# A change to a kernel

A Trainium2 kernel in raw Bass. Each change is traced through the code before it is run; then its result is given, and at the end why.

## The inputs

From the reference program:

~~~python
D_MODEL = 1024
BATCH = 1
SEQ = 1024
DEPTH = 1
CTX_LEN = 256
GRID_W = 64
D_MIX = D_MODEL
D_GMLP = D_MIX // 2
G_A = 4
GA_DIM = D_GMLP // G_A
CHUNK_A = 2 * GRID_W
D_MLSTM = D_MIX - D_GMLP
H_B = 4
HV = D_MLSTM // H_B
HK = HV // 2
D_QK = H_B * HK
CONV_W = 3
CHUNK_B = 128
N_GATES = 4 * H_B
D_IN = 2 * D_GMLP + 2 * D_QK + 2 * D_MLSTM + N_GATES
D_FF = 4 * D_MODEL
ALPHA = (2 * DEPTH) ** 0.25
BETA = (8 * DEPTH) ** -0.25
LN_EPS = 1e-5
_first_inputs = first_inputs
_narrow_inputs = first_inputs
DEPTH_2 = 2
HEAD_DIM = 64
ROT_DIM = HEAD_DIM // 4
ROPE_THETA = 500000.0
BLOCK = 128
NORM_EPS = 1e-6
RWKV_HEADS = 6
RWKV_WIDTH = RWKV_HEADS * HEAD_DIM
DECAY_RANK = 64
ICL_RANK = 64
GN_EPS = 64e-5
DECAY_SCALE = math.exp(-0.5)
DSA_HEADS = 4
DSA_WIDTH = DSA_HEADS * HEAD_DIM
IDX_HEADS = 8
IDX_DIM = 32
IDX_ROT_DIM = IDX_DIM // 4
DSA_TOPK = 256
DIL_WINDOWS = (128, 512, 2048)
DIL_RATES = (1, 4, 16)
DIL_GROUPS = 3
DIL_HEADS_PER_GROUP = 2
PLE_DIM = 256
def setup_inputs(seed=0):
    out = dict(first_inputs(seed))
    for name, value in second_inputs(seed + 1).items():
        if name != "x":
            out[name + "_2"] = value
    return out
def setup_inputs(seed=0):
    import zlib
    import numpy as np
    out = dict(_drawn_inputs(seed))
    spreads = {}
    factors = {'norm_g_2': 8.0,
     'rwkv_w_up_2': 200.0,
     'rwkv_a0_2': 8.0,
     'rwkv_a_up_2': 4.734,
     'rwkv_k_k_2': 200.0,
     'rwkv_k_a_2': 8.0,
     'rwkv_r_k_2': 5.496,
     'rwkv_ln_g_2': 200.0,
     'rwkv_ln_b_2': 200.0,
     'ple_norm_g_2': 200.0,
     'p_2': 57.995,
     'rwkv_w0_2': 39.774,
     'ple_w_gate_2': 64.0,
     'ple_w_proj_2': 58.278}
    for name, (base, spread) in spreads.items():
        noise = np.random.default_rng([zlib.crc32(name.encode()), seed]).standard_normal(out[name].shape)
        drawn = base * np.exp(spread * noise) if base else spread * noise
        out[name] = __import__('jax').numpy.asarray(drawn.astype(out[name].dtype))
    for name, factor in factors.items():
        out[name] = (out[name] * factor).astype(out[name].dtype)
    return out
~~~

## The kernel

This version passes the check below. Parts that the changes do not touch are left out, as marked.

~~~python
from collections import Counter
from contextlib import ExitStack
import math
import numpy as np
from itertools import chain, islice
import concourse.bass as bass
from concourse import mybir
F32 = mybir.dt.float32
U8 = mybir.dt.uint8
BF16 = mybir.dt.bfloat16
ALU = mybir.AluOpType
ACT = mybir.ActivationFunctionType
X = mybir.AxisListType.X
P = 128
D = 1024
KC = D // P
SEQ = 1024
CTX = 256
NT = SEQ // P
NTC = CTX // P
DMA = 16
COL = 512
D_IN = 2576
H_B, HK, HV = 4, 64, 128
G_A, GA = 4, 128
# ... lines 26 to 28 left out
VA = HV + 1
# ... lines 30 to 33 left out
START = 0
# ... lines 35 to 60 left out
    def sb(self, name, shape, dt=F32):
        return self.stack.enter_context(self.nc.sbuf_tensor(f"{self.name}_{name}", shape, dt))
    def ps(self, name, shape, dt=F32):
        return self.stack.enter_context(self.nc.psum_tensor(f"{self.name}_{name}", shape, dt))
    def sem(self, name):
        s = self.numbers.enter_context(self.nc.semaphore(f"{self.name}_{name}"))
        self.sems.append(s)
        return s
# ... lines 69 to 85 left out
        self.eng, self.sem, self.base, self.k, self.n = eng, sem, trip * per_trip, 0, per_trip
# ... lines 87 to 107 left out
def zin_weights(sp, A, W, c):
    w = 256 if c in (0, 2) else COL
    w_v = A["w_in"][0].rearrange("(k p) n -> p k n", p=P)
    sp.dma_start(W["wt"][c % 2][:, :, 0:w], w_v[:, :, ZIN_CHUNKS[c]:ZIN_CHUNKS[c] + w]).then_inc(W["w_in"][c % 2], DMA)
    if c == 0:
        sp.dma_start(W["wt"][0][:, :, 256:272], w_v[:, :, 2560:2576]).then_inc(W["w_in"][0], DMA)
def front(nc, A, hT, hC, W):
    NA, NCH, G = NT + NTC, 4, 4
# ... lines 116 to 286 left out
def mlstm_in(nc, A, S, hT, hC, WO):
    NJ, NA = 2 * H_B, NT + NTC
    W = SEQ + CTX + 1
# ... lines 290 to 292 left out
    CHUNKS = ZIN_CHUNKS
# ... lines 294 to 304 left out
    with Phase(nc, "zin") as ph:
# ... lines 306 to 340 left out
        with ph.block() as block:
            @block.sync
            def _(sp):
                def keep(j):
# ... lines 345 to 351 left out
                    for to, hs, cs in ((n, slice(0, 2), slice(0, 4)), (back(n), slice(2, 4), slice(4, 8))):
# ... lines 353 to 367 left out
                sp.dma_start(S["z2"][0:1, :].rearrange("o (a b) -> (o a) b", a=8), zero[:, :]).then_inc(z2_zero, DMA)
                for r, (c, n) in enumerate(ROUNDS):
# ... lines 370 to 372 left out
                    if r - 1 in ADA_AT:
# ... lines 374 to 378 left out
                        if i + 1 == N_ADA:
                            for j in range(2):
                                sp.wait_ge(row_kept[j], START + N_ADA // 2 * DMA)
                            for q in range(2):
                                sp.dma_start(WO["out"][:, q, :, :], A["w_out"][0][:, q * COL:(q + 1) * COL].rearrange("(k p) n -> p k n", p=P)).then_inc(WO["loaded"], DMA)
                            sp.dma_start(WO["gate"][:, :], rows_to_all(S["mod"][0, 2 * D:3 * D])).then_inc(WO["loaded"], DMA)
# ... lines 385 to 398 left out
            def _(gp):
                gp.wait_ge(WO["loaded"], START + 3 * DMA)
# ... lines 401 to 405 left out
            def _(pe):
# ... lines 407 to 458 left out
                def second(j):
# ... lines 460 to 467 left out
                    for h in range(H_B):
                        b = 64 * (h % 2)
                        out = px[:, (h // 2) * P:(h // 2 + 1) * P] if b else pa[:, 2, (h // 2) * P:(h // 2 + 1) * P]
                        at = slice(off(n), off(n) + P)
# ... lines 472 to 584 left out
            def _(dve):
# ... lines 586 to 590 left out
                def conv(q):
# ... lines 592 to 594 left out
                    s(dve.tensor_scalar(y, x[:, 1:W + 1], cw[:, 1, b:b + 1], None, ALU.mult))
                    s(dve.scalar_tensor_tensor(y, x[:, 0:W], cw[:, 0, b:b + 1], y, ALU.mult, ALU.add))
                    dve.scalar_tensor_tensor(y, x[:, 2:W + 2], cw[:, 2, b:b + 1], y, ALU.mult, ALU.add).then_inc(convd, 1)
# ... lines 598 to 663 left out
                for c in (0, CTX + 1, W + 1):
# ... lines 665 to 717 left out
    at = ROW_LAT + MID_ORDER[n] * P
    sp.dma_start(M["uv"][n % 3], S["z1"][at:at + P, 0:1024].rearrange("p (a n) -> p a n", a=2)).then_inc(M["z_in"][n % 3], DMA)
def mid_load_o(sp, S, M, n):
    at = ROW_LAT + MID_ORDER[n] * P
# ... lines 722 to 1015 left out
def mid(nc, A, S, ph, W, M, F, hT, Z):
    row = lambda q: S["mod"][0, q * D:(q + 1) * D]
    NG = G_A
    ident, wsT, bs, rows, big, scale, shift, H, const_in = (M[n] for n in "ident wsT bs rows big scale shift H const_in".split())
    w_out, w_ready = W["out"], W["ready"]
# ... lines 1021 to 1033 left out
        ph.sem(n) for n in "gstep mstep dstep scale_ready mixed_ready y_ready".split())
# ... lines 1035 to 1037 left out
    group = lambda q: slice(q * P, (q + 1) * P)
    def turn_index(kind, n):
# ... lines 1040 to 1045 left out
        return order.index((kind, n))
    with ph.block() as block:
# ... lines 1048 to 1098 left out
        def _(dve):
# ... lines 1100 to 1121 left out
            def residual(n):
# ... lines 1123 to 1127 left out
                for c in range(2):
                    at = slice(c * COL, (c + 1) * COL)
# ... lines 1130 to 1161 left out
            def token_sums():
# ... lines 1163 to 1165 left out
                lo, hi, q = slice(0, KC // 2), slice(KC // 2, KC), 2 * P
# ... lines 1167 to 1240 left out
        def _(pe):
            def mix(n):
# ... lines 1243 to 1245 left out
                for q in range(NG):
# ... lines 1247 to 1284 left out
    Z["bk"] = Z["held"].enter_context(nc.psum_tensor(name, [P, 8, COL], F32))
    return Z["bk"]
def mlp(nc, A, S, F, hT, Z):
# ... lines 1288 to 1292 left out
    group = lambda q: slice(q * P, (q + 1) * P)
# ... lines 1294 to 1298 left out
    first_of = lambda kind, half, pair=0: rounds.index((kind, half, pair, 0))
# ... lines 1300 to 1303 left out
    with Phase(nc, "mlp") as ph:
# ... lines 1305 to 1317 left out
        bk = hold_banks(nc, Z, "mlp_bk")
# ... lines 1319 to 1327 left out
        LAST = slice((NT - 1) * P, NT * P)
        w2 = A["w2"][0].rearrange("(f p) n -> p f n", p=P)
        N_CONST = 6
        LO, HI = slice(0, KC // 2), slice(KC // 2, KC)
        tok = lambda half, j: slice((2 * half + j) * QT, (2 * half + j + 1) * QT)
# ... lines 1333 to 1348 left out
        with ph.block() as block:
            @block.sync
            def _(sp):
# ... lines 1352 to 1378 left out
                for i in range(2, NR // 2):
# ... lines 1380 to 1385 left out
                    if i in stores:
                        g = stores.index(i)
# ... lines 1388 to 1404 left out
            def _(dve):
# ... lines 1406 to 1454 left out
                def combine_up(n):
                    u = up_index(n)
                    b26, b74 = bk[:, 4 * (u % 2), :], bk[:, 4 * (u % 2) + 2, :]
                    t1, t2 = slice(0, QT), slice(QT, 2 * QT)
# ... lines 1459 to 1475 left out
                def combine_pass(g):
                    lo, hi = slice(0, COL), slice(COL, D)
# ... lines 1478 to 1748 left out
            def _(pe):
# ... lines 1750 to 1753 left out
                def up(n):
# ... lines 1755 to 1761 left out
                    c1, c2 = slice(0, QT), slice(QT, 2 * QT)
# ... lines 1763 to 1884 left out
def first_block(nc, A, S, hT, Z):
    with Phase(nc, "first") as fp:
        W = {"out": carve(Z["room"], 0, [2, KC, COL]), "gate": Z["room"][:, 8 * D:9 * D], "loaded": fp.sem("w_loaded"), "ready": fp.sem("w_ready"),
             "scond": carve(Z["room"], 9 * D, [KC, 32]), "sel": fp.sb("sel", [P, 2])}
        W["w_in"] = [fp.sem(f"zin_w{j}") for j in range(2)]
        F = {"big": fp.sb("big", [P, KC * COL]), "scale": fp.sb("scale", [P, KC]), "shift": fp.sb("shift", [P, KC])}
        wt1 = carve(F["big"], 0, [KC, COL])
        with nc.sbuf_tensor("hC", [P, KC, CTX], F32) as hC, nc.sbuf_tensor("zin_wt0", [P, KC, COL], F32) as wt0:
            W["wt"] = [wt0, wt1]
            front(nc, A, hT, hC, W)
            mlstm_in(nc, A, S, hT, hC, W)
        F["last"] = fp.sb("last", [P, 2 * H_B * VA])
        with Phase(nc, "mid") as ph:
            M = mid_buffers(ph, F)
            mlstm_chain(nc, A, S, M, F, hT, wt1)
            mid(nc, A, S, ph, W, M, F, hT, Z)
        mlp(nc, A, S, F, hT, Z)
def scratch(nc):
    shapes = {"mod": (2, 6 * D), "z1": (ROWS_Z1, D_IN), "num": (10, P, 8, VA), "own": (10, P, 4, VA), "qT": (10, P, 2, P),
              "sc": (10, P, 4, 8), "t1": (SEQ, D), "xa": (SEQ, D), "x": (SEQ, D)}
    return {k: nc.dram_tensor(f"s_{k}", s, F32, kind="Internal").ap() for k, s in shapes.items()}
# ... lines 1906 to 1922 left out
HD = 64
# ... lines 1924 to 1926 left out
RW = 384
RWH = RW // HD
# ... lines 1929 to 1932 left out
IN2 = DIL0 + 4 * 384
# ... lines 1934 to 1938 left out
def heads(ap, n=RWH):
# ... lines 1940 to 1942 left out
    V, at = {}, 0
# ... lines 1944 to 1955 left out
def rwkv_spare(spare):
    V, at = {}, 0
    for n, shape in (("la", [2, RW]), ("k2", [2, RW]), ("bb", [2, RW]), ("t1", [RW]), ("f", [6, RW]), ("fn", [RW]), ("x4", [4, RW]), ("wdT", [P]),
                     ("yo", [4, RW + RWH])):
# ... lines 1960 to 1962 left out
class Opening:
    NAMES = "wd_turned wdT_ready lowrank pre halved sig cums cums_out ex_ready fn_ready f_ready x4_ready r6_ready step".split()
    def __init__(self, ph, L, hT, V, low, high):
        self.sem = {n: ph.sem(n) for n in self.NAMES}
        self.L, self.V, self.low, self.high = L, V, low, high
        self.zc, self.kk = rwkv_buffers(hT)
# ... lines 1969 to 2010 left out
    def vector(self, dve):
        s, V = self.sem, self.V
        la, k2, bb, t1, f, fn, x4, yo = (self.spare[n] for n in ("la", "k2", "bb", "t1", "f", "fn", "x4", "yo"))
        rows, kk0 = V["rows"], self.kk[:, 0, :]
# ... lines 2015 to 2044 left out
        dve.tensor_reduce(yo[:, 0, RW:RW + RWH], heads(t1[:, :]), X, ALU.add).then_inc(s["r6_ready"], 1)
# ... lines 2046 to 2053 left out
def rwkv_rows(sp, S, hT, in_, m):
    zc, kk = rwkv_buffers(hT)
    sp.dma_start(zc[:, m % 4, :], S["z2"][m * P + 1:(m + 1) * P + 1, 0:RW_IN]).then_inc(in_[m % 4], DMA)
    sp.dma_start(kk[:, m % 4, :], S["kk"][m * P:(m + 1) * P, :]).then_inc(in_[m % 4], DMA)
def rwkv(nc, A, S, l, hT, Z, L, W, ph):
    NG = 3
    LV = 5
    with ph:
# ... lines 2062 to 2065 left out
        zc, kk = rwkv_buffers(hT)
# ... lines 2067 to 2069 left out
        xT = ph.sb("xT", [P, NG, 4, P])
        mT = ph.sb("mT", [P, 2, RWH, 4, HD])
        Tb = ph.sb("Tb", [P, 2, NG, 2, 2, HD])
        PS = ph.sb("PS", [P, RWH, HD])
# ... lines 2074 to 2080 stand in the diff
        rope_step, rope_gstep = ph.sem("rope_step"), ph.sem("rope_gstep")
        names = ("ext_ready turned xT_ready scores masked TT_first T_turned p_made p_out t_made t_out "
                 "dv_made dv_ready uw_made uw_ready last_made tr_ready r2_ready S_made S_ready y_read zeroed").split()
        (ext_ready, turned, xT_ready, scores, masked, TT_first, T_turned, p_made, p_out, t_made, t_out,
# ... lines 2085 to 2088 left out
        K = NG * LV
        pairs = lambda ap: ap.rearrange("p (m t) -> p m t", t=P)
        half = lambda c: (slice(64 * c, 64 * c + 64), slice(64 * (1 - c), 64 * (1 - c) + 64))
        col = lambda h: slice(h * HD, (h + 1) * HD)
        part = lambda m, q: zc[:, m % 4, q * RW:(q + 1) * RW]
        blocks = lambda ap: ap.rearrange("p (m t) -> p m t", t=HD)
        both = (slice(0, 64), slice(64, 128))
        T_of = lambda n, h, pr: Tb[pr, n % 2, h // 2, 0, h % 2, :]
        TT_of = lambda n, h, pr: Tb[pr, n % 2, h // 2, 1, h % 2, :]
        with ph.block() as block:
            @block.sync
            def _(sp):
                def load(m):
                    sp.wait_ge(last_made, START + m - 3)
                    sp.wait_ge(ext_ready, START + m - 3)
                    rwkv_rows(sp, S, hT, in_, m)
                def store(n):
# ... lines 2106 to 2111 stand in the diff
                sp.dma_start(W["proj"][:, :, :], A["ple_w_proj_2"][l].rearrange("(k p) n -> p k n", p=P)).then_inc(W["loaded"][2], DMA)
# ... lines 2113 to 2124 stand in the diff
                    b, c = m % 2, m % 3
                    if m >= 3:
                        gp.wait_ge(last_made, START + m - 2)
# ... lines 2128 to 2133 left out
                    gp.tensor_tensor(wv[:, c, :, HD:P], heads(kk[:, m % 4, :]), heads(f[:, 3, :]), ALU.mult)
                    gp.tensor_tensor(heads(dg[:, c, :]), heads(f[:, 5, :]), bc_mid(id64[:, :], RWH), ALU.mult).then_inc(ext_ready, 1)
# ... lines 2136 to 2139 left out
                gp.wait_ge(t_made, START + K * NT)
# ... lines 2141 to 2147 left out
            def _(dve):
# ... lines 2149 to 2159 left out
                def keys(m):
# ... lines 2161 to 2170 left out
                    tt(bb[:, b, :], kk[:, m % 4, :], la[:, 1, :], ALU.mult)
# ... lines 2172 to 2178 left out
                    dve.tensor_reduce(yo[:, m % 4, RW:RW + RWH], heads(t1[:, :]), X, ALU.add).then_inc(r6_ready, 1)
# ... lines 2180 to 2190 left out
                def scaled(m):
                    b = m % 2
                    dve.wait_ge(f_ready, START + m + 1)
                    dve.wait_ge(turned, START + NG * m)
                    dve.tensor_tensor(x4[:, 0, :], kk[:, m % 4, :], f[:, 1, :], ALU.mult)
# ... lines 2196 to 2202 left out
                def mask(n, h):
                    dve.wait_ge(scores, START + n * RWH + h + 1)
# ... lines 2205 to 2207 left out
                def first_pairs(n, g):
                    L = mT[:, n % 2, 2 * g:2 * g + 2, 0, :]
                    dve.wait_ge(masked, START + n * RWH + 2 * g + 2)
                    s(dve.scalar_tensor_tensor(L, L, -1.0, bc_mid(id64[:, :], 2), ALU.mult, ALU.add))
                    dve.tensor_tensor(Tb[:, n % 2, g, 1, :, :], L, bc_mid(first[:, :], 2), ALU.mult).then_inc(TT_first, 1)
                def take_P(n, k):
                    q, g = divmod(k, NG)
                    dve.wait_ge(p_made, START + n * K + k + 1)
# ... lines 2216 to 2237 left out
                for n in range(NT + 1):
# ... lines 2239 to 2250 left out
                    if n == NT:
                        dve.wait_ge(L["dil_const"], START + 2 * DMA)
                        dve.wait_ge(L["dil_in"][0][0], START + 2 * dil_n_in(0) * DMA)
                        dve.wait_ge(turned, START + NG * NT)
                        dil_rope(dve, Z, rope_step, 0, 0, rope_tmp[0]).then_inc(L["roped"][0], 1)
                    if n <= NT:
                        rest = side(n)
                        if n < NT:
                            for k in range(K):
# ... lines 2260 to 2266 left out
            def _(act):
# ... lines 2268 to 2292 left out
                def turn_in(n, q):
                    act.wait_ge(turned, START + NG * n + q + 1)
# ... lines 2295 to 2318 left out
                def take_first(n, g):
                    act.wait_ge(T_turned, START + NG * n + g + 1)
                    act.activation(Tb[:, n % 2, g, 0, :, :], blocks(bk[:, 1 + g, 0:2 * HD]), ACT.Copy).then_inc(t_out, 1)
                def take_T(n, k):
                    g = k % NG
                    act.wait_ge(t_made, START + n * K + k + 1)
                    if k < K - NG:
                        act.activation(Tb[:, n % 2, g, :, :, :].rearrange("p a h t -> p (a h t)"), bk[:, 2 + k % 2, 0:4 * HD], ACT.Copy).then_inc(t_out, 1)
                    else:
                        act.activation(Tb[:, n % 2, g, 1, :, :], blocks(bk[:, 2 + k % 2, 2 * HD:4 * HD]), ACT.Copy).then_inc(t_out, 1)
                def side(n):
# ... lines 2330 to 2334 left out
                    if behind:
                        yield from take_S(n - 1, 0)
                        yield
# ... lines 2338 to 2343 stand in the diff
                    if n < NT:
                        for q in range(NG):
                            turn_in(n, q)
# ... lines 2347 to 2354 left out
                    if n <= NT:
                        rest = side(n)
                        if n < NT:
                            for g in range(NG):
                                take_first(n, g)
                            for k in range(K):
# ... lines 2361 to 2366 stand in the diff
            def _(pe):
                def turn_low(m):
                    pe.wait_ge(in_[m % 4], START + (m // 4 + 1) * 2 * DMA)
# ... lines 2370 to 2374 left out
                def low(m):
# ... lines 2376 to 2378 left out
                    for q in range(2):
                        pr = slice(64 * q, 64 * q + 64)
# ... lines 2381 to 2386 left out
                def turns(n):
                    pe.wait_ge(x4_ready, START + n + 1)
                    pe.wait_ge(t_out, START + (K + NG) * n)
                    for q in range(NG):
# ... lines 2391 to 2393 left out
                def score(n, g):
                    banks = ((3, 0), (1, 2), (3, 0))[g]
                    if g < 2:
                        pe.wait_ge(xT_ready, START + NG * n + (1, 3)[g])
                    else:
                        pe.wait_ge(masked, START + RWH * n + 2)
# ... lines 2400 to 2405 left out
                def turn_first(n, g):
                    pe.wait_ge(TT_first, START + NG * n + g + 1)
                    pe.wait_ge(masked, START + RWH * n + 3 + g)
# ... lines 2409 to 2412 left out
                def make_P(n, k):
                    g = k % NG
                    pe.wait_ge(t_out, START + (K + NG) * n + k + 1)
                    if k == 0:
                        pe.wait_ge(masked, START + RWH * (n + 1))
# ... lines 2418 to 2421 left out
                def make_T(n, k):
                    g = k % NG
                    pe.wait_ge(p_out, START + n * K + k + 1)
                    if k >= 2:
                        pe.wait_ge(t_out, START + (K + NG) * n + NG + k - 1)
                    for h in range(2):
                        if k < K - NG:
# ... lines 2429 to 2433 left out
                def values(n):
# ... lines 2435 to 2437 left out
                    for h in range(RWH):
# ... lines 2439 to 2441 left out
                def solved(n):
                    pe.wait_ge(dv_ready, START + n + 1)
                    pe.wait_ge(t_out, START + (K + NG) * (n + 1))
# ... lines 2445 to 2448 left out
                    for h in range(RWH):
# ... lines 2450 to 2452 left out
                def outputs(n):
# ... lines 2454 to 2459 left out
                    for h in range(RWH):
# ... lines 2461 to 2464 left out
                def chunks(n, hs):
# ... lines 2466 to 2476 left out
                    if hs[-1] == RWH - 1:
                        mm.then_inc(last_made, 1)
                def carry(n, c):
# ... lines 2480 to 2485 left out
                    for h in range(RWH):
                        pe.matmul(bk[pr, 7, col(h)], r2[pr, col(h)], St[pr, col(h)], start=False, stop=h == RWH - 1, skip_group_check=True)
                        mm = pe.matmul(bk[po, 6, col(h)], tr[pr, col(h)], St[pr, col(h)], start=False, stop=h == RWH - 1, skip_group_check=True)
                    mm.then_inc(S_made, 1)
                def tail(n):
# ... lines 2491 to 2499 left out
                    yield
                    yield
# ... lines 2502 to 2507 stand in the diff
                    ahead, behind = n + 1 < NT, n >= 1
                    if ahead:
# ... lines 2510 to 2526 left out
                    if n < NT:
                        for g in range(NG):
                            turn_first(n, g)
                        make_P(n, 0)
                        for k in range(K):
# ... lines 2532 to 2537 stand in the diff
def rope(s, dve, x, x1, x2, cos, sin, ta, tb):
    s(dve.tensor_tensor(ta[0], x1, cos, ALU.mult))
# ... lines 2540 to 2584 left out
def dsa_attend(nc, A, S, l_, hT, Z, L_, B, sc, rph):
    NM = NT * DSA_H
    R = rwkv_constants(A, l_, L_["early"])
    with Phase(nc, "datt") as ph:
        room = Z["room"]
        ident, causal = L_["ident"], B["causal"]
        gt = carve(room, 0, [2, SEQ])
        pre, mask = [room[:, 2 * SEQ:3 * SEQ], B["ikT"]], B["iqT"]
        wt, kept_out = carve(room, 3 * SEQ, [KC, RW]), B["ot"][:, 0, :, :]
        n6, kk = carve(room, 9536, [NT, RWH]), B["kk"]
        cand, ones = room[:, 6 * SEQ:7 * SEQ], room[:, 7 * SEQ:8 * SEQ]
        need = ph.sb("need", [P, 1])
        att = ph.sb("att", [P, 4, SEQ])
        nm, l = ph.sb("nm", [P, NM]), ph.sb("l", [P, NM])
        pT = ph.sb("pT", [P, 4, 4, P])
        o = carve(room, 8 * SEQ, [2, DSA_H, HD])
# ... lines 2601 to 2618 left out
        with ph.block() as block:
            @block.sync
            def _(sp):
# ... lines 2622 to 2624 left out
                sp.dma_start(tiles(S["kk"], slice(0, RW)), kk[:, :, :]).then_inc(L_["kk_stored"], DMA)
                sp.wait_ge(kept_taken, START + len(KEPT))
                _, c, w = WIN_CHUNKS[-1]
                z2 = S["z2"][1 + KEPT[0] * P:SEQ + 1, :]
                sp.dma_start(tiles(z2, slice(c, c + w)), kept_out[:, KEPT[0]:NT, :]).then_inc(L_["last_stored"], DMA)
# ... lines 2630 to 2635 left out
                for i, t in enumerate(TILE_ORDER):
                    sp.wait_ge(row_done, START + i + 1)
                    sp.dma_start(S["y2"][t * P:(t + 1) * P, :], o[:, i % 2, :, :].rearrange("p h c -> p (h c)")).then_inc(stored[i % 2], DMA)
            @block.tensor
            def _(pe):
# ... lines 2641 to 2653 left out
                def scores(p):
# ... lines 2655 to 2660 left out
                    for c in range(0, L, COL):
                        w = min(COL, L - c)
                        for h in range(2):
                            pr = slice(64 * h, 64 * h + 64)
# ... lines 2665 to 2675 left out
                def values(u):
# ... lines 2677 to 2681 left out
                    for b in range(nb):
                        for h in range(2):
                            mm = pe.matmul(po[64 * h:64 * h + 64, i % 2, p % 2 * P:(p % 2 + 1) * P], B["v"][:, b0 + b, :], pT[:, (2 * u + h) % 4, b, :],
# ... lines 2685 to 2743 left out
            def _(dve):
# ... lines 2745 to 2790 left out
                def keys_out(c):
                    by_head = lambda v: v[:, 2 * c:2 * c + 2, :].rearrange("p n (h c) -> p n h c", h=RWH)
                    dve.tensor_tensor(by_head(kk), by_head(kk), n6[:, 2 * c:2 * c + 2, :].unsqueeze(3).to_broadcast([P, 2, RWH, HD]), ALU.mult).then_inc(kk_ready, 1)
# ... lines 2794 to 2815 left out
            def _(act):
# ... lines 2817 to 2821 left out
                def take(k):
                    nb = units[k // 2][2]
                    act.wait_ge(turned, START + k + 1)
                    act.activation(pT[:, k % 4, 0:nb, :], tp[:, k % 2, 0:nb, :], ACT.Copy).then_inc(pT_ready, 1)
# ... lines 2826 to 2854 left out
def dil_views(rows, gi):
    if RATES[gi] == 1:
        return [(slice(0, P), slice(0, NT), rows.rearrange("(n p) c -> p n c", p=P))]
    if RATES[gi] == 4:
        v = rows.rearrange("(b j r) c -> b j r c", r=4, j=P)
        return [(slice(0, P), slice(b, NT, 2), v[b]) for b in range(2)]
    v = rows.rearrange("(j n m) c -> m j n c", n=NT, m=2)
    return [(slice(64 * m, 64 * m + 64), slice(0, NT), v[m]) for m in range(2)]
# ... lines 2863 to 2869 left out
def dil_rows(sp, S, Z, L, gi):
    z = dil_buffers(Z)[0]
    for q in range(3):
        c = DIL0 + 384 * q + P * gi
        for pr, ns, src in dil_views(S["z2"][1:SEQ + 1, :][:, c:c + P], gi):
# ... lines 2875 to 2889 left out
def dilated(nc, A, S, l, Z, L, W):
    NG = 3
    with Phase(nc, "dil") as ph:
# ... lines 2893 to 2896 left out
        pT = carve(L["spare"], 4096, [2, 4, P])
        o = carve(L["spare"], 5120, [NG, NT, P + 4])
# ... lines 2899 to 2907 left out
        NM = NG * NT
        has_prev = lambda m: (m // NT == 0 and m > 0) or (m // NT == 1 and m % 2 == 1)
        wide = lambda m: 2 * P if has_prev(m) else P
        n_in = lambda gi: len(dil_views(S["y2"], gi))
        y3 = S["y3"].rearrange("t b c -> t (b c)")
        with ph.block() as block:
            @block.sync
            def _(sp):
                for k, (dst, src) in enumerate(((W["out"], A["w_out_2"][l]), (W["gate"], A["ple_w_gate_2"][l]))):
                    for c in (0, COL):
                        sp.dma_start(dst[:, :, c:c + COL], src[:, c:c + COL].rearrange("(k p) n -> p k n", p=P)).then_inc(W["loaded"][k], DMA)
                for gi in range(NG):
                    sp.wait_ge(o_out, START + (gi + 1) * NT)
                    for pr, ns, dst in dil_views(y3[:, gi * (P + 4):(gi + 1) * (P + 4)], gi):
                        sp.dma_start(dst, o[pr, gi, ns, :]).then_inc(L["y3_stored"][gi], DMA)
            @block.vector
            def _(dve):
                def take_scores(m):
# ... lines 2926 to 2930 left out
                    gi, n = divmod(m, NT)
# ... lines 2932 to 2935 left out
                def take_o(m):
                    gi, n = divmod(m, NT)
# ... lines 2938 to 2950 left out
            def _(act):
                def take_qk(j):
                    gi, n = divmod(2 * j, NT)
# ... lines 2954 to 2957 left out
                def exps(m):
                    gi, n = divmod(m, NT)
# ... lines 2960 to 2965 left out
                def take_pT(m):
# ... lines 2967 to 2970 left out
                    act.activation(pT[:, m % 2, 0:2 * k, :], pt[:, m % 2, 0:2 * k, :], ACT.Copy).then_inc(pT_ready, 1)
# ... lines 2972 to 2981 left out
            def _(pe):
                def turn_qk(j):
                    gi, n = divmod(2 * j, NT)
# ... lines 2985 to 2991 left out
                def scores(m):
                    gi, n = divmod(m, NT)
# ... lines 2994 to 2997 left out
                    for h in range(2):
                        pr = slice(64 * h, 64 * h + 64)
# ... lines 3000 to 3011 left out
                def values(m):
                    gi, n = divmod(m, NT)
# ... lines 3014 to 3018 left out
                    for h in range(2):
                        for b in range(k):
                            mm = pe.matmul(po[:, h * HD:(h + 1) * HD], pT[:, m % 2, k * h + b, :], z[:, gi, n + 1 - k + b, 4 + h, :],
# ... lines 3022 to 3037 left out
def tail(nc, A, S, l, ph, W, hT, Z, L, out):
# ... lines 3039 to 3041 left out
    y1, vg, yc = carve(L["spare"], 0, [2, RW + RWH]), carve(L["spare"], 780, [2, 2, RW]), carve(L["spare"], 2316, [2, RW])
    m6, v6 = ph.sb("m6", [P, RWH]), ph.sb("v6", [P, 2, RWH])
# ... lines 3044 to 3057 left out
    bk = hold_banks(nc, Z, f"tail_bk{l}")
# ... lines 3059 to 3062 left out
    names = "mstep exped mix_ready scaled_y merged turned taken_a taken_v proj_made projected wo_made x1_half x1_ready sq1 var1 sd1 rs1 xa_ready".split()
    mstep, exped, mix_ready, scaled_y, merged, turned, taken_a, taken_v, proj_made, projected, wo_made, x1_half, x1_ready, sq1, var1, sd1, rs1, xa_ready = (
        ph.sem(n) for n in names)
# ... lines 3066 to 3069 left out
    def turn_index(kind, n):
# ... lines 3071 to 3078 left out
        return order.index((kind, n))
    with ph.block() as block:
        @block.sync
        def _(sp):
            def rows(n):
                at = slice(n * P, (n + 1) * P)
# ... lines 3085 to 3088 left out
                sp.dma_start(y1[:, n % 2, :], S["y1"][at, :]).then_inc(y_in[n % 2], DMA)
                sp.dma_start(vg[:, n % 2, :, :].rearrange("p a c -> p (a c)"), S["z2"][n * P + 1:(n + 1) * P + 1, 2 * RW:4 * RW]).then_inc(y_in[n % 2], DMA)
                sp.dma_start(yr[:, n % 2, RW:RW + 256], S["y2"][at, :]).then_inc(y_in[n % 2], DMA)
                sp.dma_start(gd[:, n % 2, :], S["z2"][n * P + 1:(n + 1) * P + 1, DIL0 + 1152:DIL0 + 1536]).then_inc(y_in[n % 2], DMA)
            def residual(n):
                at = slice(n * P, (n + 1) * P)
# ... lines 3095 to 3098 left out
            def store(n):
                at = slice(n * P, (n + 1) * P)
# ... lines 3101 to 3106 left out
            def branch(gi):
                sp.wait_ge(L["y3_stored"][gi], START + dil_n_in(gi) * DMA)
                sp.dma_start(yd[:, :, gi, :], S["y3"].rearrange("(n p) b c -> p n b c", p=P)[:, :, gi, :]).then_inc(ml_in, DMA)
# ... lines 3110 to 3114 left out
            branch(2)
            residual(0)
            rows(1)
# ... lines 3118 to 3123 stand in the diff
                    sp.wait_ge(wg_made, START + 2 * NT - 2)
                    win_weights(sp, A, Z, l + 1, 0, Z["win_w"][l + 1])
                if p >= 2:
# ... lines 3127 to 3133 left out
        def _(gp):
# ... lines 3135 to 3140 left out
            for n in range(NT):
# ... lines 3142 to 3145 left out
                s(gp.tensor_tensor(heads(V), heads(V), bc_last(y1[:, j, RW:RW + RWH], HD), ALU.mult))
# ... lines 3147 to 3154 left out
        def _(dve):
# ... lines 3156 to 3172 left out
            def center(n):
                j = n % 2
                y = heads(y1[:, j, 0:RW])
# ... lines 3176 to 3203 left out
            def first_sum(n):
                dve.wait_ge(x_in[n % 4], START + (n // 4 + 1) * DMA)
                for c in range(2):
                    at = slice(c * COL, (c + 1) * COL)
# ... lines 3208 to 3217 left out
                    dve.wait_ge(turned, START + turn_index(2, n - 1) + 1)
                dve.scalar_tensor_tensor(xa[:, :], x[:, n % 4, :], ss[:, 0, n:n + 1], g[:, 0, :], ALU.mult, ALU.mult).then_inc(xa_ready, 1)
            def second_sum(n):
# ... lines 3221 to 3227 stand in the diff
                dve.tensor_tensor(x[:, n % 4, :], x[:, n % 4, :], sg[:, :], ALU.add).then_inc(x2_ready, 1)
            def second_norm(n):
# ... lines 3230 to 3269 left out
        def _(act):
# ... lines 3271 to 3298 left out
            def take_projected(n):
                for c in range(2):
                    act.wait_ge(proj_made, START + 2 * n + c + 1)
                    act.activation(hT[:, 4 * c:4 * c + 4, n * P:(n + 1) * P], wp[:, c, :].rearrange("p (k t) -> p k t", t=P),
                                   ACT.Copy).then_inc(projected, 1)
            take_projected(0)
            take_projected(1)
# ... lines 3306 to 3308 left out
            take_projected(2)
            take_projected(3)
            for p in range(-1, NT + 3):
# ... lines 3312 to 3325 left out
                    squares(x1_ready, sq1, 0, p)
                    root(var1, sd1, 0, p)
                if 0 <= p + 2 < NT:
# ... lines 3329 to 3336 stand in the diff
        def _(pe):
            def turn(kind, n, ready, src):
                k = turn_index(kind, n)
# ... lines 3340 to 3348 left out
            def out_product(n, c):
# ... lines 3350 to 3354 left out
                for q in range(KC):
                    mm = pe.matmul(wo[:, c, :], yT[:, n % 2, q, :], W["out"][:, q, c * COL:(c + 1) * COL], start=q == 0, stop=q == KC - 1)
                mm.then_inc(wo_made, 1)
            def gate_product(n, c):
                k = turn_index(2, n)
                pe.wait_ge(W["loaded"][1], START + 2 * DMA)
# ... lines 3361 to 3364 left out
                for q in range(KC):
                    mm = pe.matmul(wg[:, c, :], xT[:, n % 2, q, :], W["gate"][:, q, c * COL:(c + 1) * COL], start=q == 0, stop=q == KC - 1)
                mm.then_inc(wg_made, 1)
# ... lines 3368 to 3374 stand in the diff
                    mm = pe.matmul(wp[:, u, 0:win_cols], hT[:, q, u * P:(u + 1) * P], win_wt[:, q, 0:win_cols], start=q == 0, stop=q == KC - 1)
                if u == WIN_AHEAD[l + 1] - 1:
                    mm.then_inc(win_made, 1)
            def proj_product(n):
                for c in range(2):
                    if n >= 1:
                        pe.wait_ge(projected, START + 2 * n - 1 + c)
                    for q in range(2):
                        mm = pe.matmul(wp[:, c, :], W["pT"][:, q, n * P:(n + 1) * P], W["proj"][:, q, c * COL:(c + 1) * COL], start=q == 0, stop=q == 1)
                    mm.then_inc(proj_made, 1)
            pe.wait_ge(W["loaded"][2], START + 2 * DMA)
            for n in range(4):
                proj_product(n)
            pe.wait_ge(W["loaded"][0], START + 2 * DMA)
            for p in range(-1, NT + 3):
# ... lines 3390 to 3402 left out
                if two and not last:
                    turn(3, p - 2, xb_ready, xb)
                if one and now:
# ... lines 3406 to 3413 stand in the diff
                pe.wait_ge(win_made, START + 1)
WIN_CHUNKS = [("idx", DSA0 + 384, 296), ("qkv", DSA0, 384), ("dg", DSA0 + 680, 256), ("", DIL0, 384), ("v", 2 * RW, RW), ("", DIL0 + 384, 384),
              ("g", 3 * RW, RW), ("gate", DIL0 + 1152, 384), ("low", 4 * RW, P), ("r", 0, RW), ("k", RW, RW), ("", DIL0 + 768, 384)]
KEPT = list(range(NT - 3, NT))
# ... lines 3418 to 3422 left out
def win2(nc, A, S, l, hT, Z, L, B, sc):
    CHUNKS = WIN_CHUNKS
# ... lines 3425 to 3428 left out
    shapes = [i for i in order if CHUNKS[i][0] in ("g", "low")]
    G, LOW, R, K = (next(i for i, c in enumerate(CHUNKS) if c[0] == n) for n in ("g", "low", "r", "k"))
# ... lines 3431 to 3434 left out
    with Phase(nc, "win2") as ph:
# ... lines 3436 to 3438 left out
        n6, k_k = carve(room, 9536, [NT, RWH]), room[:, 9584:9584 + RW]
        ikd, kd = carve(early, 0, [NT, 4, IDX_D]), carve(early, 1024, [NT, 2, HD])
        ot, kk, ident, causal = B["ot"], B["kk"], L["ident"], B["causal"]
        zp = ph.sb("zp", [P, NT, RW])
        rl = ph.sb("rl", [P, 4, 2, COL])
        bk = Z["bk"]
# ... lines 3445 to 3452 left out
        z2 = S["z2"][1:SEQ + 1, :]
        def shift(eng, i, step, q0, done):
            w = CHUNKS[i][2]
            q = order.index(i)
# ... lines 3457 to 3463 left out
        with ph.block() as block:
            @block.sync
            def _(sp):
# ... lines 3467 to 3483 left out
                for i, (kind, c, w) in enumerate(CHUNKS):
# ... lines 3485 to 3490 left out
                    if i in order:
                        q = order.index(i)
# ... lines 3493 to 3497 left out
                        sp.dma_start(zp[0:1, 0, 0:w], S["z2"][0:1, c:c + w]).then_inc(zp_in, DMA)
                        shifted(q)
                        if i in shapes:
                            sp.wait_ge(shaped, START + shapes.index(i) + 1)
                    sp.dma_start(tiles(z2, slice(c, c + w)), ot[:, j, :, 0:w]).then_inc(stored[j], DMA)
                kind, c, w = CHUNKS[-1]
                for t0, t1 in ((0, 3), (3, KEPT[0])):
                    sp.wait_ge(evicted, START + (NCH - 1) * NT + t1)
                    sp.dma_start(tiles(z2[t0 * P:t1 * P, :], slice(c, c + w)), ot[:, slot(NCH - 1), t0:t1, 0:w]).then_inc(last_stored, DMA)
# ... lines 3507 to 3509 left out
            def _(pe):
# ... lines 3511 to 3535 left out
                def score(g):
# ... lines 3537 to 3541 left out
                    for r in range(4):
                        pr = slice(32 * r, 32 * r + 32)
# ... lines 3544 to 3562 left out
            def _(act):
# ... lines 3564 to 3580 left out
                def place(n, qT, kT):
                    at = slice(n % NT * P, (n % NT + 1) * P)
# ... lines 3583 to 3594 left out
                def shape(i):
                    kind, c, w = CHUNKS[i]
                    z = ot[:, slot(i), :, 0:w] if kind == "g" else ot[:, slot(i), :, 0:64]
                    act.wait_ge(g_shifted, START + order.index(i) + 1)
                    act.activation(z, z, ACT.Silu if kind == "g" else ACT.Tanh).then_inc(shaped, 1)
                def key_squares():
                    for c in range(2):
                        at = slice(c * NT // 2, (c + 1) * NT // 2)
                        act.wait_ge(keyed, START + c + 1)
                        act.activation(zp[:, at, :], kk[:, at, :], ACT.Square).then_inc(squared, 1)
# ... lines 3605 to 3634 left out
            def _(dve):
# ... lines 3636 to 3680 left out
                by_head = lambda t: t.rearrange("p n (h c) -> p n h c", h=RWH)
                dve.wait_ge(mu_in, START + (len(order) + 1) * DMA)
                shift(dve, K, dstep, ON_POOL, d_shifted)
                dve.wait_ge(d_shifted, START + 1)
                halves = [slice(c * NT // 2, (c + 1) * NT // 2) for c in range(2)]
                for at in halves:
                    dve.tensor_tensor(kk[:, at, :], ot[:, slot(K), at, 0:RW], bc_mid(k_k[:, :], NT // 2), ALU.mult).then_inc(keyed, 1)
# ... lines 3688 to 3695 left out
def layer(nc, A, S, l, hT, Z, out):
    with Phase(nc, "layer") as lp:
# ... lines 3698 to 3704 left out
        with ExitStack() as st:
            sb = lambda n, sh: st.enter_context(nc.sbuf_tensor(f"{n}_{l}", sh, F32))
            B = {"qT": sb("d_qT", [P, 2, SEQ]), "kT": sb("d_kT", [P, SEQ]), "iqT": sb("d_iqT", [P, 2, SEQ]), "ikT": sb("d_ikT", [P, SEQ]),
                 "v": sb("d_v", [P, NT, HD]), "iw": sb("d_iw", [P, NT, IDX_H]), "g": sb("d_g", [P, NT, 256]),
                 "lo": sb("d_lo", [P, NS]), "hi": sb("d_hi", [P, NS]), "causal": sb("d_causal", [P, P]),
                 "ot": carve(spare, 0, [2, NT, RW]), "kk": carve(spare, 6144, [NT, RW])}
            sc = [sb(f"d_sc{t}", [P, (t + 1) * P]) for t in range(T0, NT)]
            win2(nc, A, S, l, hT, Z, L, B, sc)
            Z["held"].close()
# ... lines 3714 to 3720 stand in the diff
            tail(nc, A, S, l, ph, W, hT, Z, L, out)
            if out is not None:
                Z["held"].close()
# ... lines 3724 to 3726 left out
def constants_2():
# ... lines 3728 to 3748 left out
    pos = np.arange(SEQ).reshape(NT, P)
    c["rope_dsa"] = np.ascontiguousarray(np.concatenate([table(pos, 16), table(pos, 8)], -1).transpose(1, 0, 2, 3))
    orders = []
# ... lines 3752 to 3757 left out
            o = np.stack([np.concatenate([np.arange(64) * 16 + 2 * n + m for m in range(2)]) for n in range(NT)])
        orders.append(o)
# ... lines 3760 to 3766 stand in the diff
    Phase.retired, Phase.blocks = [], 0
    S = scratch(nc)
    S.update(scratch_2(nc))
    with Phase(nc, "across") as ph:
        hT = ph.sb("hT", [P, KC, SEQ])
# ... lines 3772 to 3777 left out
def kernel(**inputs):
# ... lines 3779 to 3787 left out
    out = nc.dram_tensor("out_y", (SEQ, D), F32, kind="ExternalOutput").ap()
    build_program(nc, A, out)
    r = run_bass_kernel_spmd(nc, [{f"in_{n}": a for n, a in arrays.items()}], core_ids=[0])
    return r.results[0]["out_y"].reshape(1, SEQ, D)
~~~

## The check

Each version is built for the chip and then run in the instruction-level simulator with its race detector on. The run must end, and the outputs must be finite and agree with the reference within bounds. A version can fail by a data race, a semaphore race, a deadlock, NaN or inf, wrong values, a read of memory that it has not written, or a refusal by the build. The simulator fills memory that was never written with NaN and refuses most reads of bytes that still belong to an earlier tile.

## Change 1, to the kernel above

~~~diff
--- before.py
+++ after.py
@@ -2074,7 +2074,12 @@
         wv, uw = ph.sb("wv", [P, 3, RWH, P]), ph.sb("uw", [P, RWH, P])
         r2, tr = ph.sb("r2", [P, RW]), ph.sb("tr", [P, RW])
         St = ph.sb("St", [P, RW])
+        pl = ph.sb("pl", [P, 2, D])
+        pl_made, pl_taken, pl_stored = ph.sem("pl_made"), ph.sem("pl_taken"), W["pl_stored"]
         bk = ph.ps("bk", [P, 8, 512])
+        pl_bank = bk[:, 3, 256:512]
+        quarter = lambda q: slice(q * 256, (q + 1) * 256)
+        PL_AT = (9, 11)
         first_in, const_in, in_ = L["rw_first"], L["rw_const"], L["rw_in"]
         (wd_turned, wdT_ready, lowrank, pre, halved, sig, cums, cums_out, ex_ready, fn_ready, f_ready, x4_ready, r6_ready,
          step) = (O.sem[n] for n in O.NAMES)
@@ -2106,6 +2111,9 @@
                     sp.wait_ge(y_read, START + n + 1)
                     sp.wait_ge(r6_ready, START + n + 1)
                     sp.dma_start(S["y1"][n * P:(n + 1) * P, :], yo[:, n % 4, :]).then_inc(stored[n % 4], DMA)
+                def store_projected(i):
+                    sp.wait_ge(pl_taken, START + 4 * (i + 1))
+                    sp.dma_start(S["pl"][i * P:(i + 1) * P, :], pl[:, i % 2, :]).then_inc(pl_stored[i % 2], DMA)
                 dil_constants(sp, A, Z, L)
                 dil_rows(sp, S, Z, L, 0)
                 sp.dma_start(W["pT"][:, :, :], A["pT_2"][l].rearrange("(k p) t -> p k t", p=P)).then_inc(W["loaded"][2], DMA)
@@ -2113,12 +2121,16 @@
                 for m in range(4, NT):
                     load(m)
                     store(m - 4)
+                    if m % 2 == 0:
+                        store_projected((m - 4) // 2)
                     if m < 6:
                         for j in range(2):
                             sp.wait_ge(L["y2_stored"][j], START + NT // 2 * DMA)
                         dil_rows(sp, S, Z, L, m - 3)
                 for n in range(NT - 4, NT):
                     store(n)
+                    if n % 2 == 0:
+                        store_projected(n // 2)
             @block.gpsimd
             def _(gp):
                 def ends(m):
@@ -2338,6 +2350,12 @@
                         yield
                         yield from take_S(n - 1, 1)
                         yield from take_y(n - 1)
+                def take_projected(f):
+                    i, q = divmod(f, 4)
+                    act.wait_ge(pl_made, START + f + 1)
+                    if i >= 2:
+                        act.wait_ge(pl_stored[i % 2], START + DMA)
+                    act.activation(pl[:, i % 2, quarter(q)], pl_bank, ACT.Copy).then_inc(pl_taken, 1)
                 for n in range(NT + 1):
                     if n + 1 < NT:
                         low(n + 1)
@@ -2361,6 +2379,8 @@
                                 take_T(n, k)
                                 if k >= 3:
                                     next(rest, None)
+                                if k in PL_AT:
+                                    take_projected(2 * n + PL_AT.index(k))
                         for _ in rest:
                             pass
             @block.tensor
@@ -2502,6 +2522,16 @@
                     yield
                     carry(n, 1)
                     yield
+                def projected(n, k):
+                    f = 2 * n + PL_AT.index(k)
+                    i, q = divmod(f, 4)
+                    if f == 0:
+                        pe.wait_ge(W["loaded"][2], START + 2 * DMA)
+                    pe.wait_ge(pl_taken, START + f)
+                    pe.wait_ge(t_out, START + (K + NG) * n + NG + k - 1)
+                    for j in range(2):
+                        mm = pe.matmul(pl_bank, W["pT"][:, j, (NT // 2 + i) * P:(NT // 2 + i + 1) * P], W["proj"][:, j, quarter(q)], start=j == 0, stop=j == 1)
+                    mm.then_inc(pl_made, 1)
                 pe.wait_ge(first_in, START + N_FIRST * DMA)
                 pe.wait_ge(zeroed, START + 1)
                 for n in range(NT + 1):
@@ -2532,6 +2562,10 @@
                             if k + 1 < K:
                                 make_P(n, k + 1)
                             next(rest, None)
+                            if k in PL_AT:
+                                projected(n, k)
+                            if k - 2 in PL_AT:
+                                pe.wait_ge(pl_taken, START + 2 * n + PL_AT.index(k - 2) + 1)
                             make_T(n, k)
                     for _ in rest:
                         pass
@@ -3118,6 +3152,10 @@
             residual(1)
             sp.dma_start(g[:, 0, :], rows_to_all(A["ple_norm_g_2"][l])).then_inc(g_in, DMA)
             sp.dma_start(g[:, 1, :], rows_to_all(A["final_norm_g_2"] if last else A["norm_g_2"][l + 1])).then_inc(g_in, DMA)
+            for i in range(NT // 2):
+                sp.wait_ge(W["pl_stored"][i % 2], START + 2 * DMA)
+                at = slice((NT // 2 + i) * P, (NT // 2 + i + 1) * P)
+                sp.dma_start(hT[:, :, at], S["pl"][i * P:(i + 1) * P, :].rearrange("p (k t) -> p k t", t=P)).then_inc(W["pl_in"], DMA)
             for p in range(NT + 2):
                 if p == NT and not last:
                     sp.wait_ge(wo_made, START + 2 * NT)
@@ -3221,7 +3259,10 @@
                 for c in range(2):
                     at = sg[:, c * COL:(c + 1) * COL].rearrange("p (k t) -> p k t", t=P)
                     dve.wait_ge(sigmoid, START + 2 * n + c + 1)
-                    dve.wait_ge(projected, START + 2 * n + c + 1)
+                    if n < NT // 2:
+                        dve.wait_ge(projected, START + 2 * n + c + 1)
+                    else:
+                        dve.wait_ge(W["pl_in"], START + NT // 2 * DMA)
                     ins = dve.tensor_tensor(at, at, hT[:, 4 * c:4 * c + 4, n * P:(n + 1) * P], ALU.mult)
                 ins.then_inc(gated, 1)
                 dve.wait_ge(gated, START + n + 1)
@@ -3329,8 +3370,6 @@
                     deviations(p + 2)
                 if 0 <= p + 1 < NT and p != 0:
                     take(1, p + 1)
-                if p + 5 < NT:
-                    take_projected(p + 5)
                 if 0 <= p - 1 < NT - 1:
                     sigmoids(p - 1)
         @block.tensor
@@ -3368,7 +3407,7 @@
             def win_tile(u):
                 k = turn_index(3, u)
                 pe.wait_ge(Z["win_w"][l + 1], START + DMA)
-                pe.wait_ge(projected, START + 2 * NT)
+                pe.wait_ge(projected, START + NT)
                 pe.wait_ge(taken_a, START + k + 1)
                 pe.wait_ge(taken_v, START + k + 1)
                 for q in range(KC):
@@ -3406,8 +3445,6 @@
                     gate_product(p - 1, 0)
                 if 0 <= p + 1 < NT:
                     turn(1, p + 1, merged, yr[:, (p + 1) % 2, :])
-                if p + 5 < NT:
-                    proj_product(p + 5)
                 if one and now:
                     gate_product(p - 1, 1)
             if not last:
@@ -3714,7 +3751,8 @@
             rph = Phase(nc, "rwkv")
             dsa_attend(nc, A, S, l, hT, Z, L, B, sc, rph)
         with Phase(nc, "tail") as ph:
-            W = {"proj": ph.sb("w_proj", [P, 2, D]), "pT": ph.sb("pT", [P, 2, SEQ]), "loaded": [ph.sem(f"w_loaded{k}") for k in range(3)]}
+            W = {"proj": ph.sb("w_proj", [P, 2, D]), "pT": ph.sb("pT", [P, 2, SEQ]), "loaded": [ph.sem(f"w_loaded{k}") for k in range(3)],
+                 "pl_stored": [ph.sem(f"pl_stored{j}") for j in range(2)], "pl_in": ph.sem("pl_in")}
             rwkv(nc, A, S, l, hT, Z, L, W, rph)
             W["out"], W["gate"] = ph.sb("w_out", [P, KC, D]), ph.sb("w_gate", [P, KC, D])
             dilated(nc, A, S, l, Z, L, W)
@@ -3760,7 +3798,7 @@
     c["rope_dil"] = np.ascontiguousarray(table(np.concatenate(orders), 16).transpose(1, 0, 2, 3))
     return c
 def scratch_2(nc):
-    shapes = {"z2": (SEQ + 1, IN2), "y1": (SEQ, RW + RWH), "y2": (SEQ, 256), "kk": (SEQ, RW), "y3": (SEQ, 3, P + 4)}
+    shapes = {"z2": (SEQ + 1, IN2), "y1": (SEQ, RW + RWH), "y2": (SEQ, 256), "kk": (SEQ, RW), "y3": (SEQ, 3, P + 4), "pl": (SEQ // 2, D)}
     return {k: nc.dram_tensor(f"s_{k}", s, F32, kind="Internal").ap() for k, s in shapes.items()}
 def build_program(nc, A, out):
     Phase.used.clear()
~~~

### Trace

1. The diff, hunk by hunk.
   - `rwkv` setup: SBUF `pl` [P,2,1024]; semaphores `pl_made`, `pl_taken`; `pl_stored` from `W`; `pl_bank = bk[:, 3, 256:512]`; `PL_AT = (9, 11)`.
   - SP: `store_projected(i)`, called at m=4, 6 and n=4, 6, writes DRAM `S["pl"]`.
   - ACT: `take_projected(f)` after `take_T` at k=9, 11.
   - PE: `projected(n,k)` before `make_T`, and a `pl_taken` wait at k=11, 13.
   - `tail` SP: four loads `S["pl"]` -> `hT` tiles 4..7, on `pl_in`.
   - `second_sum`: waits `projected` for n<4, `pl_in` otherwise.
   - `tail` ACT and PE: the p+5 projections go; `win_tile` waits `projected` >= NT.
   - `layer` adds `pl_stored[0..1]` and `pl_in` to the tail phase; `scratch_2` adds `pl` (512,1024).

2. Does the PE write bank 3 while ACT still reads it? `make_T` at odd k uses bank `2 + k % 2` = 3, columns 0:256. At k=9, `projected` waits `t_out` >= 18n + 3 + 8, which is three `take_first` and `take_T` 0..7. `take_T(n,7)` is the last reader of bank 3, so it is finished. `make_P(n,0)` already waited for every mask of tile n.

3. Does `make_T(n,9)`, issued right after `projected(n,9)`, collide with the ACT copy of `pl_bank`? ACT runs `take_T(n,9)` first, which waits `t_made` >= 15n + 10, the completion of `make_T(n,9)`. Only then does it read `pl_bank`. The next bank 3 writer, `projected(n,11)`, waits `pl_taken` >= 2n+1; `make_T(n,13)` waits 2n+2. `make_T(n,10)` is in bank 2. No collision on these lines. The side generator's banks are left out.

4. Accumulation bits: the Trainium skill (PSUM) says a first matmul clears the bits of the whole bank over its quadrants. `projected` opens and closes its two-matmul group without another matmul between, and `make_T` begins afterwards. Clearing leaves the data, so the finished `pl_bank` result survives `make_T(n,9)`. Operands are f32 SBUF, the output is 256 f32 columns in one bank, which is legal.

5. Are operands loaded? `W["pT"]` and `W["proj"]` each give 16 to `loaded[2]`; at f=0 the PE waits 32. Closed.

6. ACT slot reuse. f=8 is i=2, n=4: waits `pl_stored[0]` >= 16, the store of i=0. f=12 is i=3, n=6: waits `pl_stored[1]` >= 16, i=1. The store of i=2 waits `pl_taken` >= 12, after ACT met its wait, so the two increments of one semaphore cannot mix.

7. Can SP block the kernel? At m=4 it waits `pl_taken` 4, which comes in tile 1 at k=11. The following `load(5)` already needs `last_made` >= 2, that is, tile 1 finished. At m=6 it waits 8, in tile 3; `load(7)` needs `last_made` >= 4. At n=4 it waits 12 (tile 5); at n=6, 16 (tile 7). `store(5)` and `store(7)` need `y_read` 6 and 8, later still. No cycle.

8. Values. `pl[:, i % 2, quarter(q)]` holds tokens of tile 4+i, columns 256q onward. The DRAM row is read as `p (k t) -> p k t` into `hT[:, :, at]`, the same layout the removed `take_projected` gave through `hT[:, 4*c:4*c+4, ...]`. Tiles 4 and 7 land at columns 512 and 896. Correct.

9. Tail counts. Four remaining projections give `projected` 8 = NT, so `win_tile`'s wait is met and covers the last `wp` reads. `pl_in` reaches 64, and DVE waits 4*16 = 64 for all n >= 4. Both `pl_stored` reach 32 before the first load of either parity, so the DRAM read follows its write. Later writes of `hT` for the next layer follow `second_sum` through the sum and turn chain. Closed.

10. Now the lifetime of `pl`: it is `ph.sb` in the `rwkv` phase, which ends when `rwkv` returns. The stores of i=2 and i=3 read it by DMA and report only to `pl_stored`. Who waits for 32 before those bytes are reused? The printed waits are ACT's `START + DMA` (the first store of each parity) and the tail's `START + 2 * DMA`. The SP block ends with `store(n)` and `store_projected(n // 2)`, with no completion wait after them.

11. What is placed there next? Right after `rwkv(...)`, `layer` allocates `W["out"]` and `W["gate"]`, 32768 bytes per partition each, above `proj` and `pT`. The printed `rwkv` buffers before `pl` are: `xT` 6144, `mT` 12288, `Tb` 6144, `PS` 1536, `wv` 9216, `uw` 3072, `r2` and `tr` 3072, `St` 1536. They total 43008, so `pl` stands near 43008..51200, plus anything in unseen lines. `W["gate"]` takes 32768..65536 from the same base. If the freed space is reused in stack order, they overlap.

12. What orders the two? `dilated` SP opens with `sp.dma_start(dst[:, :, c:c + COL], ...)` into `W["out"]` and `W["gate"]`, with no wait in front. The earlier reader is a DMA on the same queue. The Trainium skill (DMA) says nothing orders DMAs across the 16 engines, and that the completion semaphore is the order an author has. An engine barrier at the block's end would order issue, not the store's reads.

13. Could the phase's end drain it? That code is left out. The printed code carries waits across phases: `dsa_attend` stores from `o` in the room, and `rwkv` waits `y2_stored` before `dil_rows` 1 and 2. That suggests block ends do not drain DMAs. `pl_stored` belongs to the tail phase, so a per-phase wait over `rwkv`'s own semaphores would miss it too.

14. Space: `W["out"]` plus `W["gate"]` need 65536 bytes above the same base, more than the printed 51200 of `rwkv` with `pl`. Growth gives no clear refusal.

15. Weighing: PSUM order, counts, layout and progress all close. The open place is the final stores of `pl`, unordered with the `W["gate"]` loads into reused bytes. In time the i=3 store likely finishes well before, but no printed wait says so, and a race detector judges order. The forecast is a data race on SBUF, with doubt over the unseen phase exit and exact addresses.

Verdict before the run: it fails with a data race (chance of passing: 43 in 100).

### Result

The version passed the check. It also gave the right result on a Trainium2 chip.

## Why change 1 passed

A near version failed with a data race:

~~~text
PsumBankConflict: PSUM bank conflict (core 0): Activation READ(rwkv_bk) and the earlier PE WRITE(rwkv_bk) both use PSUM bank 3, partitions 0-31, and nothing orders them: the earlier instruction is PE instruction #4103 and engine Activation is only synchronized with PE instructions through #4092.
Prior Instruction I-13541 :  PE Matmult out=[dt.float32@rwkv_bk_set+1728:[[4096, 64], [1, 64]]] in=[dt.float32@rwkv_Tb_set+704:[[1536, 64], [1, 64]], dt.float32@rwkv_PS_set+320:[[384, 64], [1, 64]]] start_tensor_calc=True stop_tensor_calc=True tile_size=(64, 64) tile_position=(0, 0) 
[cut]
~~~

From that version to this one:

~~~diff
--- before.py
+++ after.py
@@ -2080,4 +2080,5 @@
         pl_bank = bk[:, 3, 256:512]
         quarter = lambda q: slice(q * 256, (q + 1) * 256)
+        PL_AT = (9, 11)
         first_in, const_in, in_ = L["rw_first"], L["rw_const"], L["rw_in"]
         (wd_turned, wdT_ready, lowrank, pre, halved, sig, cums, cums_out, ex_ready, fn_ready, f_ready, x4_ready, r6_ready,
@@ -2379,6 +2380,6 @@
                                 if k >= 3:
                                     next(rest, None)
-                                if k in (10, 13):
-                                    take_projected(2 * n + (k > 10))
+                                if k in PL_AT:
+                                    take_projected(2 * n + PL_AT.index(k))
                         for _ in rest:
                             pass
@@ -2522,13 +2523,14 @@
                     carry(n, 1)
                     yield
-                def projected(f, k):
+                def projected(n, k):
+                    f = 2 * n + PL_AT.index(k)
                     i, q = divmod(f, 4)
                     if f == 0:
                         pe.wait_ge(W["loaded"][2], START + 2 * DMA)
-                    if k == 0:
-                        pe.wait_ge(pl_taken, START + f)
-                    mm = pe.matmul(pl_bank, W["pT"][:, k, (NT // 2 + i) * P:(NT // 2 + i + 1) * P], W["proj"][:, k, quarter(q)], start=k == 0, stop=k == 1)
-                    if k == 1:
-                        mm.then_inc(pl_made, 1)
+                    pe.wait_ge(pl_taken, START + f)
+                    pe.wait_ge(t_out, START + (K + NG) * n + NG + k - 1)
+                    for j in range(2):
+                        mm = pe.matmul(pl_bank, W["pT"][:, j, (NT // 2 + i) * P:(NT // 2 + i + 1) * P], W["proj"][:, j, quarter(q)], start=j == 0, stop=j == 1)
+                    mm.then_inc(pl_made, 1)
                 pe.wait_ge(first_in, START + N_FIRST * DMA)
                 pe.wait_ge(zeroed, START + 1)
@@ -2561,10 +2563,8 @@
                                 make_P(n, k + 1)
                             next(rest, None)
-                            if k == 9:
-                                projected(2 * n, 0)
-                                projected(2 * n, 1)
-                            if k == 12:
-                                projected(2 * n + 1, 0)
-                                projected(2 * n + 1, 1)
+                            if k in PL_AT:
+                                projected(n, k)
+                            if k - 2 in PL_AT:
+                                pe.wait_ge(pl_taken, START + 2 * n + PL_AT.index(k - 2) + 1)
                             make_T(n, k)
                     for _ in rest:
~~~

The easiest place to break was PSUM bank 3, which `pl_bank` shares with `make_T` at odd k (`2 + k % 2`). A skill page says two engines must not touch one bank and quadrant together, even at different columns.

In the near version, ACT copied `pl_bank` after `take_T(n, 10)`. The PE's `make_T(n, 11)` waited only for `take_T` through 9, so nothing ordered it with that copy. The message fits this: offset 1728 is bank 3, column 192, and `rwkv_Tb_set+704` with `rwkv_PS_set+320` is group 2, head 5. At odd k, group 2 is k = 5 or 11, and 11 is the one next to the copy after k = 10.

Now ACT copies after `take_T` 9 and 11, whose `t_made` waits cover the last bank 3 write. The next bank 3 writers wait for the copy: `projected(n, 11)` by `pe.wait_ge(pl_taken, START + f)`, and `make_T(n, 13)` by the added `if k - 2 in PL_AT` wait.

The old k = 12 product had a second gap: bank 3's last reader was `take_T(n, 11)`, needing `t_out` 18n + 15, while `make_P(n, 13)` ensured only 18n + 14. At k = 9 and 11 the new `t_out` wait, 18n + k + 2, equals what `make_P(n, k + 1)` already waited for. The version also ran correctly on the chip.

The trace in hindsight. Steps 2 to 4 closed the real PSUM risk. Steps 10 and 11 count correctly; the forecast went wrong in steps 12 and 15, which took order that no printed wait gives for order that does not exist. Step 13 says the printed code "suggests block ends do not drain DMAs", and step 15 turned that suggestion into a race. It also assumed that `W["gate"]` lands on `pl`, which step 11 states only under an "if". The pass refutes the forecast, but it does not say which mechanism orders these accesses.

Step 12 took half of the DMA page's rule. The page also says that, within one queue of one engine, a later descriptor's completion means the earlier one has finished reading. Here the earlier DMA reads `pl` and the later one writes; both span 128 partitions from SP, so by the page's swizzle each partition likely uses the same engine. The stale-read warning is about a read after a write, the opposite hazard. That weakens the suspicion before any run; it was not tested separately. The recounted byte sum, 43008, holds, as do the semaphore counts.

To carry over. When a new product borrows spare columns of a PSUM bank, list every other writer and reader of that bank around the borrowed interval and match each to a wait. For a DMA overwriting bytes an earlier DMA reads, check queue, engines and read order before calling it a race.
